# A change to a kernel

A Trainium2 kernel in raw Bass. Each change is traced through the code before it is run; then its result is given, and at the end why.

## The inputs

From the reference program:

~~~python
D_MODEL = 1024
BATCH = 1
SEQ = 512
DEPTH = 1
GRID_W = 64
N_MEM = 256
EPS = 1e-6
Q_BLOCK = 128
NA_HEADS = 8
NA_HEAD_DIM = 64
NA_WIN_R = 8
NA_WIN_C = 16
MLA_HEADS = 8
MLA_NOPE = 64
MLA_ROPE = 32
MLA_V = 64
MLA_Q_RANK = 384
MLA_KV_RANK = 256
ROPE_BASE = 10000.0
MEM_HEADS = 4
MEM_HEAD_DIM = 128
N_EXPERTS = 16
EC_FACTOR = 2
EXPERT_FF = 1024
NA_W = NA_HEADS * NA_HEAD_DIM
MLA_W = MLA_HEADS * MLA_V
MEM_W = MEM_HEADS * MEM_HEAD_DIM
N_BRANCH = 3
IN_SIZES = [NA_W, NA_W, NA_W, MLA_Q_RANK, MLA_KV_RANK, MLA_ROPE, MEM_W, N_BRANCH * D_MODEL]
IN_COLS = int(sum(IN_SIZES))
IN_SPLITS = [int(v) for v in np.cumsum(IN_SIZES)[:-1]]
kernel_name = 'hybrid_na_mla_mem_ec_block'
_drawn_inputs = setup_inputs
def setup_inputs(seed: int = 0) -> dict:
    key = jax.random.key(seed)
    ks = jax.random.split(key, 24)
    L = DEPTH
    nrm = lambda k, shape: jax.random.normal(k, shape, jnp.float32)
    w = lambda k, shape, fan_in: nrm(k, shape) * (fan_in ** -0.5)
    gain = lambda k, shape: 1.0 + 0.05 * nrm(k, shape)
    return {
        'x': nrm(ks[0], (BATCH, SEQ, D_MODEL)),
        'mem': nrm(ks[1], (BATCH, N_MEM, D_MODEL)),
        'g_mix': gain(ks[2], (L, D_MODEL)),
        'w_in': w(ks[3], (L, D_MODEL, IN_COLS), D_MODEL),
        'na_rpb': 0.1 * nrm(ks[4], (L, NA_HEADS, 2 * NA_WIN_R - 1, 2 * NA_WIN_C - 1)),
        'mla_q_norm': gain(ks[5], (L, MLA_Q_RANK)),
        'w_mla_uq': w(ks[6], (L, MLA_Q_RANK, MLA_HEADS * (MLA_NOPE + MLA_ROPE)), MLA_Q_RANK),
        'mla_kv_norm': gain(ks[7], (L, MLA_KV_RANK)),
        'w_mla_ukv': w(ks[8], (L, MLA_KV_RANK, MLA_HEADS * (MLA_NOPE + MLA_V)), MLA_KV_RANK),
        'g_mem': gain(ks[9], (L, D_MODEL)),
        'w_mem_kv': w(ks[10], (L, D_MODEL, 2 * MEM_W), D_MODEL),
        'w_o_na': w(ks[11], (L, NA_W, D_MODEL), NA_W),
        'w_o_mla': w(ks[12], (L, MLA_W, D_MODEL), MLA_W),
        'w_o_mem': w(ks[13], (L, MEM_W, D_MODEL), MEM_W),
        'w_out': w(ks[14], (L, D_MODEL, D_MODEL), D_MODEL),
        'g_ffn': gain(ks[15], (L, D_MODEL)),
        'w_router': w(ks[16], (L, D_MODEL, N_EXPERTS), D_MODEL),
        'b_router': 0.01 * nrm(ks[17], (L, N_EXPERTS)),
        'w_gate': w(ks[18], (L, N_EXPERTS, D_MODEL, EXPERT_FF), D_MODEL),
        'w_up': w(ks[19], (L, N_EXPERTS, D_MODEL, EXPERT_FF), D_MODEL),
        'w_down': w(ks[20], (L, N_EXPERTS, EXPERT_FF, D_MODEL), EXPERT_FF),
        'g_final': gain(ks[21], (D_MODEL,)),
    }
def setup_inputs(seed=0):
    import zlib
    import numpy as np
    out = dict(_drawn_inputs(seed))
    spreads = {}
    factors = {'g_mix': 3.988,
     'na_rpb': 4.811,
     'mla_q_norm': 8.0,
     'mla_kv_norm': 8.0,
     'g_mem': 7.014,
     'b_router': 64.0,
     'g_ffn': 8.0}
    for name, (base, spread) in spreads.items():
        noise = np.random.default_rng([zlib.crc32(name.encode()), seed]).standard_normal(out[name].shape)
        drawn = base * np.exp(spread * noise) if base else spread * noise
        out[name] = __import__('jax').numpy.asarray(drawn.astype(out[name].dtype))
    for name, factor in factors.items():
        out[name] = (out[name] * factor).astype(out[name].dtype)
    return out
~~~

## The kernel

This version passes the check below. Parts that the changes do not touch are left out, as marked.

~~~python
from contextlib import ExitStack
import numpy as np
import concourse.bass as bass
from concourse import mybir
F32 = mybir.dt.float32
F32R = mybir.dt.float32r
U32 = mybir.dt.uint32
ACT = mybir.ActivationFunctionType
ALU = mybir.AluOpType
AX = mybir.AxisListType
P = 128
D = 1024
S = 512
GRID_W = 64
ROWS = S // GRID_W
N_MEM = 256
EPS = 1e-6
NA_HEADS, NA_DIM = 8, 64
WIN_R, WIN_C = 8, 16
MLA_HEADS, NOPE, ROPE, MLA_V = 8, 64, 32, 64
Q_RANK, KV_RANK = 384, 256
ROPE_BASE = 10000.0
MEM_HEADS, MEM_DIM = 4, 128
N_EXP, FF = 16, 1024
CAP = 2 * S // N_EXP
NA_W = NA_HEADS * NA_DIM
MEM_W = MEM_HEADS * MEM_DIM
MLA_QK = NOPE + ROPE
KB = D // P
TB = S // P
MB = N_MEM // P
PAIRS = N_EXP // 2
HALF = D // 2
C_Q, C_K, C_V = 0, NA_W, 2 * NA_W
C_CQ = 3 * NA_W
C_CKV = C_CQ + Q_RANK
C_KR = C_CKV + KV_RANK
C_QM = C_KR + ROPE
C_GATE = C_QM + MEM_W
MASKED = -1.0e30
QUARTERS = 4
NORM_PARTS = 4
LOWEST = -3.0e38
G_MIX, G_MEM, G_Q, G_KV, G_FFN = 0, KB, 2 * KB, 2 * KB + 3, 2 * KB + 5
GAIN_ROWS = 3 * KB + 5
COLS_PER_TILE = P // ROWS
RPB_R, RPB_C = 2 * WIN_R - 1, 2 * WIN_C - 1
TOEP_U = 3 * COLS_PER_TILE
RPB_PITCH, RPB_PAD = 64, 16
RPB_BUF = ROWS * NA_HEADS * ROWS * RPB_PITCH
SLOT_FIRST, SLOT_PREV, SLOT_MID, SLOT_NEXT, SLOT_LAST = range(5)
SLOTS = [(SLOT_FIRST, 0, True, False), (SLOT_PREV, -1, True, False), (SLOT_MID, 0, True, True),
         (SLOT_NEXT, 1, False, True), (SLOT_LAST, 0, False, True)]
def key_tiles(qb):
    return list(range(max(qb - 1, 0), min(qb + 1, TB - 1) + 1))
def table_slots(qb):
    if qb == 0:
        return SLOT_FIRST, SLOT_NEXT - SLOT_FIRST, 2
    if qb == TB - 1:
        return SLOT_PREV, SLOT_LAST - SLOT_PREV, 2
    return SLOT_PREV, 1, 3
def plan():
    jobs, steps = [], []
    def job(src, c0, n, kb):
        jobs.append((src, c0, n, kb))
        return len(jobs) - 1
    def tile(kind, args, j=None):
        steps.append(("tile", kind, args, j, 0))
    def pieces(kind, args, j, n_k, n):
        cuts = list(range(0, n_k, n))
        return ([[("part", kind, args, j, k, k + n)] for k in cuts[:-1]]
                + [[("tile", kind, args, j, cuts[-1])]])
    def weave(phase, numbers, fillers):
        n = 0
        for i, u in enumerate(numbers):
            steps.append(("unit", u, phase))
            end = len(fillers) * (i + 1) // len(numbers)
            for f in fillers[n:end]:
                steps.extend(f)
            n = end
            steps.append(("turn", u, phase))
# ... lines 82 to 109 left out
    woven = []
# ... lines 111 to 119 left out
        woven[-1].append(("end", j))
    behind = 4 * 4
    woven.insert(behind, [("tile", "ssq", ("q",), None, 0)])
    for n in range(7):
        woven[behind + 2 + n].append(("norm", "q", n))
    weave(0, range(na, mem), woven)
    woven = []
    j = job("in", C_CKV, 256, KB)
    for i in range(2):
        woven += pieces("ckv", (i, i), j, KB, 2)
    woven[-1].append(("end", j))
    woven.insert(2, [("rope_load",)])
    woven += [[], [("tile", "ssq", ("kv",), None, 0)], [("norm", "kv", n) for n in range(2)],
              [("norm", "kv", n) for n in range(2, 6)], []]
    weave(0, range(mem, mla + DRAIN), woven)
    j = job("in", C_KR - NOPE, MLA_QK, KB)
    steps.append(("latent", 0, 5))
    tile("kpe", (), j)
    steps.append(("rotate_key",))
    steps.append(("end", j))
    for c in range(2):
        j = job("uq", 4 * MLA_QK * c, 4 * MLA_QK, Q_RANK // P)
        if c == 0:
            j_kv = job("ukv", 0, 1024, KV_RANK // P)
            for i in range(4):
                tile("uq", (i, i), j)
                tile("uk", (i,), j_kv)
            steps.append(("end", j))
    for i in (4, 5):
        tile("uk", (i,), j_kv)
    for i in range(4, 8):
        tile("uq", (i, i - 4), j)
        if i < 6:
            tile("uk", (i + 2,), j_kv)
    woven = [[("tile", "vmla", (t,), j_kv, 0)] for t in range(TB)]
    woven[-1] += [("end", j_kv), ("end", j)]
    weave(1, range(mla, mla + COPY_LAG), woven)
    weave(1, range(mla + COPY_LAG, len(UNITS) + DRAIN), [])
    for n, (br, wo) in enumerate(((0, "o_na"), (2, "o_mem"), (1, "o_mla"))):
        for half in range(2):
            j = job(wo, 512 * half, 512, 4)
            for i in range(4):
                tile("o", (br, i), j)
            steps.append(("end", j))
            for c in range(2):
                j = job("in", C_GATE + br * D + 512 * half + 256 * c, 256, KB)
# ... lines 166 to 186 left out
    for n, st in enumerate(steps):
# ... lines 188 to 196 left out
        if queued and (st[0] == "latent" or st[0] in ("tile", "part") and st[3] == queued[0][1]):
# ... lines 198 to 202 left out
    steps = ordered
    return jobs, steps
def units_of(branch):
    if branch == "mem":
        return [(branch, g, qb, None) for g in range(2) for qb in range(TB)]
    return [(branch, g, qb, hp) for g in range(4) for qb in range(TB) for hp in range(2)]
UNITS, FIRST_UNIT, GROUPS = [], {}, []
# ... lines 210 to 214 left out
NORM_LAG, TURN_LAG, COPY_LAG, VALUE_LAG, OUT_LAG = 1, 2, 3, 4, 5
DRAIN = OUT_LAG
PHASES = [(0, FIRST_UNIT["mla"]), (FIRST_UNIT["mla"], len(UNITS))]
def unit_at(step, lag=0):
    _, i, phase = step
    first, end = PHASES[phase]
    return i - lag if first <= i - lag < end else None
def group_ending(step, lag):
    u = unit_at(step, lag)
    return next((n for n, g in enumerate(GROUPS) if u is not None and g[3] - 1 == u), None)
def copier(u):
    return int(u % 4 == 3)
def copies_until(u, which):
    return sum(copier(v) == which for v in range(u))
def group_of(u):
    return next(n for n, g in enumerate(GROUPS) if g[2] <= u < g[3])
def width_of(branch, qb):
    return P * len(key_tiles(qb)) if branch == "na" else S
def build(nc, ins, out):
    jobs, steps = plan()
    n_jobs = len(jobs)
    acc_of, part_acc, y_acc, bank_of = {}, {}, {}, {}
# ... lines 237 to 239 left out
    for n, st in enumerate(steps):
        if st[0] in ("tile", "part"):
# ... lines 242 to 269 left out
    def uses_until(b, n):
        return sum(bank_of[a] == b for a in range(n))
    acc_at = {}
    for n, st in enumerate(steps):
# ... lines 274 to 277 left out
    n_phase = [y_acc[5] + 2, y_acc[9] + 1]
    with ExitStack() as ctx:
        base = -(-nc.sbuf_base // 64) * 64
        def at(name, shape, off, dt=F32):
            return nc.alloc_sbuf_tensor_at(name, shape, dt, offset=base + off)
        K = 1024
# ... lines 284 to 332 left out
        h_tok = at("h_tok", [P, TB, D], 0)
# ... lines 334 to 339 left out
        R = 176 * K
# ... lines 341 to 350 left out
        down_w = [at(f"down_w{c}", [P, 4, D], off * K) for c, off in enumerate((160, 32))]
# ... lines 352 to 358 left out
        one_hot = at("one_hot", [P, S], 196 * K, F32R)
# ... lines 360 to 363 left out
        SM = 206 * K
# ... lines 365 to 375 left out
        bank = [ctx.enter_context(nc.psum_tensor(f"bank{i}", [P, 512], F32)) for i in range(8)]
        ACC, SC, TR = bank[0:3], bank[3:6], bank[6:8]
        rpb_rows = nc.dram_tensor("rpb_rows", (ROWS, NA_HEADS * ROWS, RPB_PITCH), F32, kind="Internal").ap()
        hn_rows = nc.dram_tensor("hn_rows", (S, D), F32, kind="Internal").ap()
        def sem(name):
            return ctx.enter_context(nc.semaphore(name))
# ... lines 382 to 384 left out
        rope_in, bias_in, resid_in, route_in = (sem(x) for x in ("rope_in", "bias_in", "resid_in", "route_in"))
# ... lines 386 to 390 left out
        acc_done = sem("acc_done")
# ... lines 392 to 394 left out
        latent_ready, rope_ready, kpe_spread = sem("latent_ready"), sem("rope_ready"), sem("kpe_spread")
        score_done, max_done, exp_done, p_ready, t_done = (sem(x) for x in ("score_done", "max_done", "exp_done", "p_ready", "t_done"))
        pt_done = [sem("pt_done_act"), sem("pt_done_dve")]
        silu_ready, gate_used, merged_hi, merged_lo = sem("silu_ready"), sem("gate_used"), sem("merged_hi"), sem("merged_lo")
        dve_seq = sem("dve_seq")
        hsq_done, hsum_ready, hroot_done, hr_ready, hr_stored = (sem(x) for x in ("hsq_done", "hsum_ready", "hroot_done", "hr_ready", "hr_stored"))
        hnt_ps, hnt_ready, routed, tok_ready = sem("hnt_ps"), sem("hnt_ready"), sem("routed"), sem("tok_ready")
        logit_ready, logit_tok, soft_in, soft_exp, aff_ready, aff_ps, top_ready, top_ps, slots_ready = (
            sem(x) for x in ("logit_ready", "logit_tok", "soft_in", "soft_exp", "aff_ready", "aff_ps", "top_ready", "top_ps", "slots_ready"))
        xs_in, xs_tr, xs_t_ready = sem("xs_in"), sem("xs_tr"), sem("xs_t_ready")
        gu_in = [[sem(f"gu_in{i}{c}") for c in range(4)] for i in range(2)]
        down_in = [sem(f"down_in{c}") for c in range(2)]
        chunk_used = sem("chunk_used")
        gate_mm, up_mm, sig_ready, hid_ready, hid_tr, hid_t_ready, down_mm, y_hi_ready, y_ready, hot_ready, comb_ps, summed = (
            sem(x) for x in ("gate_mm", "up_mm", "sig_ready", "hid_ready", "hid_tr", "hid_t_ready", "down_mm", "y_hi_ready", "y_ready",
                             "hot_ready", "comb_ps", "summed"))
        fin_g_in, fin_sq, fin_root, fin_inv, fin_ready, out_done = (sem(x) for x in ("fin_g_in", "fin_sq", "fin_root", "fin_inv", "fin_ready", "out_done"))
        w_src = {"in": ins["w_in"][0], "mem_kv": ins["w_mem_kv"][0], "uq": ins["w_mla_uq"][0],
                 "ukv": ins["w_mla_ukv"][0], "o_na": ins["w_o_na"][0], "o_mla": ins["w_o_mla"][0],
                 "o_mem": ins["w_o_mem"][0], "out": ins["w_out"][0]}
        grid = "(r c) d -> c r d"
        x_dram = ins["x"][0].rearrange(grid, r=ROWS)
        out_dram = out[0].rearrange(grid, r=ROWS)
        def job_shape(j):
            return jobs[j][3], jobs[j][2]
        def w_view(t, j):
            kb, n = job_shape(j)
            return t[:, 0:kb * n].rearrange("p (k n) -> p k n", k=kb)
        def wait_read(eng, n):
            for b in range(3):
                if uses_until(b, n) > 0:
                    eng.wait_ge(acc_free[b], uses_until(b, n))
        def wait_tile_read(eng, a):
            eng.wait_ge(acc_free[bank_of[a]], use_of[a] + 1)
        def wait_acc_bank(eng, a):
            if use_of[a] > 0:
                eng.wait_ge(acc_free[bank_of[a]], use_of[a])
        def quarters(j, q, end):
            n = jobs[j][2] * jobs[j][3] // QUARTERS
            return slice(n * q, n * end)
        def y_part(parts, br, g, hp):
            return parts[{"na": 0, "mla": 1, "mem": 2}[br], 2 * g + hp if br == "mem" else g]
        def probs_out(eng, u, which):
# ... lines 438 to 441 left out
            if u == first and GROUPS[g][:2] == ("mla", 0):
                eng.wait_ge(acc_done, acc_at["vmla", TB - 1] + 1)
            elif u == first and g >= 2:
                eng.wait_ge(acc_done, y_acc[g - 2] + (2 if GROUPS[g - 2][0] == "mem" else 1))
            buf = probs_t[g % 2]
            cols = slice(P * qb, P * qb + P)
            if br == "mem":
                dst = buf[:, :, 0:2, cols]
                src = TR[u % 2][:].rearrange("p (a b n) -> p a b n", a=2, b=2)
            else:
                nk = width_of(br, qb) // P
                dst = buf[:, hp, 0:nk, cols]
                src = TR[u % 2][:, 0:nk * P].rearrange("p (b n) -> p b n", b=nk)
            if which == 0:
                eng.activation(dst, src, ACT.Copy).then_inc(pt_done[0], 1)
            else:
                eng.tensor_copy(dst, src).then_inc(pt_done[1], 1)
        def tok_banks(t):
            return (bank[2], bank[3]) if t % 2 == 0 else (bank[6], bank[7])
        block = ctx.enter_context(nc.Block())
        @block.sync
        def _(sp):
            def load_job(j):
                src, c0, n, kb = jobs[j]
                if j >= 2:
                    sp.wait_ge(w_lo_ready, QUARTERS * (j - 1))
                sp.dma_start(w_view(w_raw[j % 2], j),
                             w_src[src][:, c0:c0 + n].rearrange("(k p) n -> p k n", p=P)).then_inc(raw_in[j % 2], 16)
            for m in range(MB):
                sp.dma_start(mem_tok[:, m, :], ins["mem"][0, P * m:P * m + P, :]).then_inc(mem_in[m], 16)
            load_job(0)
            for row, name, n in ((G_MIX, "g_mix", KB), (G_MEM, "g_mem", KB), (G_Q, "mla_q_norm", 3),
                                 (G_KV, "mla_kv_norm", 2), (G_FFN, "g_ffn", KB)):
                sp.dma_start(gain_rows[row:row + n, :], ins[name][0].rearrange("(k p) -> k p", p=P)).then_inc(gains_in, 16)
            for t in range(TB):
                sp.dma_start(x_tok[:, t, :], x_dram[COLS_PER_TILE * t:COLS_PER_TILE * (t + 1)]).then_inc(x_in[t], 16)
            load_job(1)
            sp.wait_ge(rpb_zeroed, 16)
            for r in range(ROWS):
                src = bass.AP(tensor=ins["na_rpb"].tensor, offset=(WIN_R - 1 - r) * RPB_C,
                              ap=[[RPB_R * RPB_C, NA_HEADS], [RPB_C, ROWS], [1, RPB_C]])
                sp.dma_start(rpb_rows[r, :, RPB_PAD:RPB_PAD + RPB_C].rearrange("(h k) n -> h k n", h=NA_HEADS), src).then_inc(rpb_in, 16)
            load_job(2)
            sp.wait_ge(rpb_in, 16 * ROWS)
            for c in range(COLS_PER_TILE):
                src = bass.AP(tensor=rpb_rows.tensor, offset=RPB_PAD - 1 - c,
                              ap=[[NA_HEADS * ROWS * RPB_PITCH, ROWS], [RPB_PITCH, NA_HEADS * ROWS], [1, TOEP_U]])
                sp.dma_start(toep[ROWS * c:ROWS * (c + 1)].rearrange("p h k u -> p (h k) u"), src).then_inc(toep_in, 16)
                if c == COLS_PER_TILE // 2 - 1:
                    load_job(3)
            sp.dma_start(route_b[:], ins["b_router"][0].partition_broadcast(P)).then_inc(bias_in, 16)
            out_job = next(j for j in range(n_jobs) if jobs[j][0] == "out")
            for j in range(4, n_jobs):
                if j == out_job + 2:
                    sp.wait_ge(acc_done, last_gate + 1)
                    sp.wait_ge(gate_used, 3 * KB)
                    for t in range(TB):
                        sp.dma_start(h_tok[:, t, :], x_dram[COLS_PER_TILE * t:COLS_PER_TILE * (t + 1)]).then_inc(resid_in, 16)
                    sp.dma_start(route_w[:], ins["w_router"][0].rearrange("(k p) e -> p k e", p=P)).then_inc(route_in, 16)
                load_job(j)
            def load_gate_up(e, i, c):
                src = ins[("w_gate", "w_up")[c // 2]][0, e, (c % 2) * 512:(c % 2 + 1) * 512, :]
                sp.dma_start(gu_w[i][c][:], src.rearrange("(k p) n -> p k n", p=P)).then_inc(gu_in[i][c], 16)
            def load_down(e, c):
                src = ins["w_down"][0, e, c * 512:(c + 1) * 512, :]
                sp.dma_start(down_w[c][:], src.rearrange("(k p) n -> p k n", p=P)).then_inc(down_in[c], 16)
            sp.wait_ge(merged_lo, KB)
            for c in range(4):
                load_gate_up(0, 0, c)
            load_down(0, 0)
            load_gate_up(1, 1, 0)
            sp.wait_ge(acc_done, n_acc)
            for t in range(TB):
                sp.wait_ge(hr_ready, t + 1)
# ... lines 516 to 521 left out
            def next_gate_up(j, i, m):
                sp.wait_ge(chunk_used, 6 * j + (3 * i - 5 + m))
                load_gate_up(2 * j + i, i, 2 * m)
                sp.wait_ge((gate_mm, up_mm)[m], 2 * j + (i - 1))
                load_gate_up(2 * j + i, i, 2 * m + 1)
            def next_down(j, i):
                sp.wait_ge(chunk_used, 6 * j + 3 * i)
                load_down(2 * j + i, 0)
                sp.wait_ge(down_mm, 2 * j + i)
                load_down(2 * j + i, 1)
            next_gate_up(1, 0, 0)
            next_gate_up(1, 0, 1)
            next_down(0, 1)
            next_gate_up(1, 1, 0)
            next_gate_up(1, 1, 1)
            next_down(1, 0)
            with sp.Fori(2, PAIRS) as j:
                next_gate_up(j, 0, 0)
                next_down(j - 1, 1)
                next_gate_up(j, 0, 1)
                next_down(j, 0)
                next_gate_up(j, 1, 0)
                next_gate_up(j, 1, 1)
            next_down(PAIRS - 1, 1)
            sp.wait_ge(xs_tr, PAIRS)
            sp.dma_start(fin_g[:], ins["g_final"].partition_broadcast(P)).then_inc(fin_g_in, 16)
            for t in range(TB):
                sp.wait_ge(fin_ready, t + 1)
                sp.dma_start(out_dram[COLS_PER_TILE * t:COLS_PER_TILE * (t + 1)], h_tok[:, t, :]).then_inc(out_done, 16)
            sp.wait_ge(out_done, 16 * TB)
        @block.gpsimd
        def _(pool):
            pool.memset(rpb_zeros[:], 0.0).then_inc(zeros_ready, 1)
            pool.memset(ones[:], 1.0).then_inc(const_ready, 1)
            pool.memset(eps_col[:], EPS).then_inc(const_ready, 1)
            pool.memset(ident[:], 0.0).then_inc(pool_seq, 1)
# ... lines 558 to 581 left out
            pool.wait_ge(exp_done, FIRST_UNIT["mla"])
            pool.wait_ge(acc_done, n_phase[0])
            for h in range(MLA_HEADS):
                pool.tensor_copy(k_mla[NOPE:MLA_QK, h, :], k_pe[NOPE:MLA_QK, :]).then_inc(kpe_spread, 1)
            pool.wait_ge(gate_used, 3 * KB)
            pool.iota(tok_int[:], pattern=[[1, S]], base=0, channel_multiplier=0).then_inc(pool_seq, 1)
# ... lines 588 to 597 left out
        def _(act):
            def split_hi(j, q, end):
                if q == 0:
                    act.wait_ge(raw_in[j % 2], 16 * (j // 2 + 1))
                    if j >= 2:
                        act.wait_ge(acc_done, job_end[j - 2])
                part = quarters(j, q, end)
                act.activation(w_hi[j % 2][:, part], w_raw[j % 2][:, part], ACT.Copy).then_inc(w_hi_ready, end - q)
            def root_table(n):
                act.activation(stat[:, 61 + n:62 + n], eps_col[:], ACT.Sqrt)
            def rms(which):
                tok, loaded, s0, cnt = (mem_tok, mem_in, 0, MB) if which == "mem" else (x_tok, x_in, MB, TB)
                for t in range(cnt):
                    act.wait_ge(loaded[t], 16)
                    if s0 + t > 0:
                        act.wait_ge(sumsq_done, s0 + t)
                    act.activation(junk[:], tok[:, t, :], ACT.Square, accum_out=stat[:, s0 + t:s0 + t + 1]).then_inc(sumsq_done, 1)
                act.wait_ge(sumsq_done, s0 + cnt)
                act.activation(stat[:, 8 + s0:8 + s0 + cnt], stat[:, s0:s0 + cnt], ACT.Sqrt, scale=1.0 / D, bias=eps_col[:]).then_inc(root_done, 1)
# ... lines 617 to 622 left out
            for n, st in enumerate(steps):
                if st[0] == "split":
                    split_hi(*st[1:])
                    continue
                if st[0] == "rms":
                    rms(st[1])
                    continue
                if st[0] == "rope_load":
                    act.wait_ge(max_done, FIRST_UNIT["mem"])
                    act.dma_start(rope_cs[NOPE:MLA_QK, 0, :], ins["rope_cos"]).then_inc(rope_in, 16)
                    act.dma_start(rope_cs[NOPE:MLA_QK, 1, :], ins["rope_sin"]).then_inc(rope_in, 16)
                    continue
                if st[0] == "latent":
                    act.wait_ge(latent_ready, 5)
                    act.wait_ge(acc_done, n_phase[0])
                    for i in range(st[1], st[2]):
                        dst, src = (cq_hi[:, i, :], c_q[:, i, :]) if i < 3 else (ckv_hi[:, i - 3, :], c_kv[:, i - 3, :])
                        act.activation(dst, src, ACT.Copy).then_inc(latent_hi, 1)
                    continue
                if st[0] in ("turn", "route", "part", "rotate_key", "norm"):
                    continue
                if st[0] == "turn_h":
                    kb = st[1]
                    act.wait_ge(hnt_ps, kb + 1)
                    if kb >= 2:
                        act.wait_ge(routed, kb - 1)
                    act.activation(hn_t[kb % 2][:], TR[kb % 2][:], ACT.Copy, scale=gain_t[:, G_FFN + kb:G_FFN + kb + 1]).then_inc(hnt_ready, 1)
                    continue
                if st[0] == "unit":
# ... lines 652 to 672 left out
                    if g is not None:
                        br = GROUPS[g][0]
                        for hp in range(2 if br == "mem" else 1):
                            a = y_acc[g] + hp
                            act.wait_ge(acc_done, a + 1)
                            act.activation(y_part(y_hi, br, GROUPS[g][1], hp)[:], ACC[bank_of[a]][:], ACT.Copy).then_inc(hi_done, 1)
                            n_hi += 1
# ... lines 680 to 692 left out
                if (kind, args) == ("uk", (0,)):
                    act.wait_ge(acc_done, n_phase[0])
                if (kind, args) == ("vmla", (0,)):
                    wait_read(act, acc_at["uq", MLA_HEADS - 1, 3] + 1)
                act.wait_ge(acc_done, a + 1)
                if kind in ("memT", "nT"):
                    kb, = args
# ... lines 700 to 720 left out
                elif kind in ("cq", "ckv"):
                    i = args[0]
                    if kind == "ckv":
                        act.wait_ge(acc_done, acc_at["ssq", "q"] + 1)
                    act.activation(square[i][:], ps[:], ACT.Square).then_inc(sq_ready, 1)
                    dst = c_q if kind == "cq" else c_kv
# ... lines 727 to 732 left out
                elif kind == "kpe":
                    act.activation(k_pe[NOPE:MLA_QK, :], ps[NOPE:MLA_QK, :], ACT.Copy, scale=MLA_QK ** -0.5).then_inc(acc_free[bank_of[a]], 1)
                elif kind == "uq":
                    act.activation(q_mla[0:NOPE, args[0], :], ps[0:NOPE, :], ACT.Copy).then_inc(hi_done, 1)
                    n_hi += 1
                elif kind == "uk":
                    act.activation(k_mla[0:NOPE, args[0], :], ps[0:NOPE, :], ACT.Copy, scale=MLA_QK ** -0.5).then_inc(acc_free[bank_of[a]], 1)
                elif kind == "vmla":
                    act.activation(v_mla[:, args[0], :], ps[:], ACT.Copy).then_inc(acc_free[bank_of[a]], 1)
# ... lines 742 to 761 left out
            act.wait_ge(routed, KB)
            act.activation(logit_t[:], bank[3][0:N_EXP, :], ACT.Copy).then_inc(logit_ready, 1)
            act.wait_ge(soft_in, 1)
            act.activation(aff[:], aff[:], ACT.Exp).then_inc(soft_exp, 1)
            with act.Fori(0, PAIRS) as j:
                for i in range(2):
                    e = 2 * j + i
                    act.wait_ge(gate_mm, e + 1)
                    act.activation(silu_s[:], bank[0][:], ACT.Sigmoid).then_inc(sig_ready, 1)
                    act.wait_ge(hid_tr, e + 1)
                    act.activation(hidden_t[:], bank[5][:].rearrange("p (c n) -> p c n", c=4), ACT.Copy).then_inc(hid_t_ready, 1)
                    act.wait_ge(down_mm, e + 1)
                    act.activation(ye_hi[:], bank[4][:], ACT.Copy, scale=slot_gain[:, bass.ds(e, 1)]).then_inc(y_hi_ready, 1)
            root_table(2)
            for t in range(TB):
                act.wait_ge(summed, 2 * TB * (N_EXP - 1) + 2 * (t + 1))
                act.activation(junk_b[:], h_tok[:, t, :], ACT.Square, accum_out=stat[:, 32 + t:33 + t]).then_inc(fin_sq, 1)
                act.wait_ge(fin_sq, t + 1)
                act.activation(stat[:, 36 + t:37 + t], stat[:, 32 + t:33 + t], ACT.Sqrt, scale=1.0 / D, bias=eps_col[:]).then_inc(fin_root, 1)
        @block.tensor
        def _(pe):
# ... lines 783 to 785 left out
            def passes(n_k, ps, lhs, rhs, k0=0, end=None):
                for k in range(k0, n_k if end is None else end):
                    (l_hi, l_lo), (r_hi, r_lo) = lhs(k), rhs(k)
                    pe.matmul(ps, l_hi, r_hi, start=(k == 0), stop=False)
                    pe.matmul(ps, l_hi, r_lo, start=False, stop=False)
                    last = pe.matmul(ps, l_lo, r_hi, start=False, stop=(k == n_k - 1))
                if end is None:
                    last.then_inc(acc_done, 1)
# ... lines 794 to 811 left out
            def turn(u):
                pe.wait_ge(p_ready, u + 1)
                if u >= 2:
                    pe.wait_ge(pt_done[copier(u - 2)], copies_until(u - 1, copier(u - 2)))
                for j in range(width_of(UNITS[u][0], UNITS[u][2]) // P):
                    last = pe.transpose(TR[u % 2][:, P * j:P * j + P], probs[u % 3][:, P * j:P * j + P], ident[:])
                last.then_inc(t_done, 1)
            def values(u):
# ... lines 820 to 827 left out
                if br == "mem":
                    for hp in range(2):
                        wait_acc_bank(pe, a + hp)
                        for m in range(MB):
                            last = pe.matmul(ACC[bank_of[a + hp]][:], v_mem[:, m, P * (2 * g + hp):P * (2 * g + hp) + P], buf[:, hp, m, :],
                                             start=(m == 0), stop=(m == MB - 1))
                        last.then_inc(acc_done, 1)
                    return
                if qb == 0:
# ... lines 837 to 846 left out
                if qb == TB - 1:
                    last.then_inc(acc_done, 1)
            for n, st in enumerate(steps):
                if st[0] in ("split", "rms", "latent", "rotate_key", "norm", "rope_load"):
# ... lines 851 to 860 left out
                if st[0] == "route":
                    kb = st[1]
                    pe.wait_ge(route_in, 16)
                    pe.wait_ge(hnt_ready, kb + 1)
                    pe.matmul(bank[3][0:N_EXP, :], route_w[:, kb, :], hn_t[kb % 2][:], start=(kb == 0), stop=(kb == KB - 1)).then_inc(routed, 1)
                    continue
                if st[0] == "unit":
                    u = unit_at(st)
                    if u is not None:
# ... lines 870 to 876 left out
                        if u >= FIRST_UNIT["mla"] and u == GROUPS[group_of(u)][2]:
                            h = 2 * UNITS[u][1] + 1
                            wait_read(pe, max(acc_at["uq", h, h % 4], acc_at["uk", h]) + 1)
                        scores(u)
                    continue
# ... lines 882 to 898 left out
                def w_cols(c0, c):
                    return lambda k: (wh[:, k, c0:c0 + c], wl[:, k, c0:c0 + c])
                if kind in ("memT", "nT"):
# ... lines 902 to 904 left out
                    for t in range(cnt):
                        last = pe.transpose(ps[:, P * t:P * t + P], tok[:, t, P * kb:P * kb + P], ident[:])
                    last.then_inc(acc_done, 1)
                    continue
                if kind == "ssq":
                    cnt = 3 if args[0] == "q" else 2
                    pe.wait_ge(sq_ready, 3 if args[0] == "q" else 5)
                    for i in range(cnt):
                        last = pe.matmul(ps[:], ones[:], square[i][:], start=(i == 0), stop=(i == cnt - 1))
                    last.then_inc(acc_done, 1)
                    continue
                nt = lambda k: (nt_hi[:, k, :], nt_lo[:, k, :])
# ... lines 917 to 966 left out
            last.then_inc(aff_ps, 1)
            pe.wait_ge(top_ready, 2)
            pe.transpose(bank[3][:, 0:N_EXP], top_v[:], ident[0:N_EXP, 0:N_EXP])
            pe.transpose(bank[3][:, N_EXP:2 * N_EXP], top_f[:], ident[0:N_EXP, 0:N_EXP]).then_inc(top_ps, 1)
            def turn_rows():
                for kb in range(KB):
                    last = pe.transpose(bank[6 + kb // 4][:, P * (kb % 4):P * (kb % 4) + P], xs_cur[:, P * kb:P * kb + P], ident[:])
                last.then_inc(xs_tr, 1)
            def send(e, tiles):
                for t in tiles:
                    if t == 0:
                        pe.wait_ge(y_ready, e + 1)
                    if t >= 2:
                        pe.wait_ge(summed, 2 * TB * e + 2 * (t - 1))
                    for hf in range(2):
                        rows = slice(CAP * hf, CAP * hf + CAP)
                        for part, y in enumerate((ye_hi, ye_lo)):
                            last = pe.matmul(tok_banks(t)[hf][:], one_hot[rows, P * t:P * t + P], y[rows, :],
                                             start=(part == 0), stop=(part == 1))
                    last.then_inc(comb_ps, 1)
            def pair(j, first=False, more=True):
                pe.wait_ge(xs_t_ready, j + 1)
                for i in range(2):
                    e = 2 * j + i
                    rows = slice(CAP * i, CAP * i + CAP)
                    before = not (first and i == 0)
                    for m in range(2):
                        for c in range(2):
                            pe.wait_ge(gu_in[i][2 * m + c], 16 * (j + 1))
                            for k in range(4):
                                for hf in range(2):
                                    last = pe.matmul(bank[m][CAP * hf:CAP * hf + CAP, :], xs_t[:, 4 * c + k, rows],
                                                     gu_w[i][2 * m + c][:, k, HALF * hf:HALF * hf + HALF],
                                                     start=(c == 0 and k == 0), stop=(c == 1 and k == 3))
                            if c == 0:
                                last.then_inc(chunk_used, 1)
                            if before and m == 1 and c == 0:
                                send(e - 1, (2, 3))
                        last.then_inc((gate_mm, up_mm)[m], 1)
                        if before and m == 0:
                            send(e - 1, (0, 1))
                    pe.wait_ge(hid_ready, e + 1)
                    for c in range(4):
                        last = pe.transpose(bank[5][:, P * c:P * c + P], hidden[:, P * c:P * c + P], ident[:])
                    last.then_inc(hid_tr, 1)
                    if i == 1 and more:
                        pe.wait_ge(xs_in, 16 * (j + 2))
                        turn_rows()
                    pe.wait_ge(hid_t_ready, e + 1)
                    for c in range(2):
                        pe.wait_ge(down_in[c], 16 * (e + 1))
                        for k in range(4):
                            for hf in range(2):
                                last = pe.matmul(bank[4][CAP * hf:CAP * hf + CAP, :], hidden_t[:, k, CAP * c:CAP * c + CAP],
                                                 down_w[c][:, k, HALF * hf:HALF * hf + HALF],
                                                 start=(c == 0 and k == 0), stop=(c == 1 and k == 3))
                        if c == 0:
                            last.then_inc(chunk_used, 1)
                    last.then_inc(down_mm, 1)
            pe.wait_ge(xs_in, 16)
            turn_rows()
            pair(0, first=True)
            with pe.Fori(1, PAIRS - 1) as j:
                pair(j)
            pair(PAIRS - 1, more=False)
            send(N_EXP - 1, range(TB))
        @block.vector
        def _(dve):
            chain = [0]
            def link(ins_):
                chain[0] += 1
                ins_.then_inc(dve_seq, 1)
                dve.wait_ge(dve_seq, chain[0])
            def split_lo(j, q, end):
                dve.wait_ge(w_hi_ready, QUARTERS * j + end)
                part = quarters(j, q, end)
                dve.tensor_tensor(w_lo[j % 2][:, part], w_raw[j % 2][:, part],
                                  w_hi[j % 2][:, part].bitcast(F32), ALU.subtract).then_inc(w_lo_ready, end - q)
            def inverse(r):
                link(dve.reciprocal(r, r))
# ... lines 1047 to 1049 left out
            def scale_rows(which):
                tok, s0, cnt = (mem_tok, 0, MB) if which == "mem" else (x_tok, MB, TB)
                dve.wait_ge(root_done, 1 if which == "mem" else 2)
                inverse(stat[:, 8 + s0:8 + s0 + cnt])
                for t in range(cnt):
                    dve.tensor_scalar(tok[:, t, :], tok[:, t, :], stat[:, 8 + s0 + t:9 + s0 + t], None, ALU.mult).then_inc(xn_ready, 1)
            n_hi = n_gate = 0
            def minus_hi(dst, ps, hi):
                return dve.tensor_tensor(dst, ps, hi.bitcast(F32), ALU.subtract)
            def norm(which, n):
                a = acc_at["ssq", which]
                dve.wait_ge(acc_free[bank_of[a]], use_of[a] + 1)
                if n < NORM_PARTS:
                    w = S // NORM_PARTS
                    cols = slice(w * n, w * n + w)
                    link(dve.reciprocal(rms_root[:, cols], rms_root[:, cols]))
                    return
                c, g0 = (c_q, G_Q) if which == "q" else (c_kv, G_KV)
                i = n - NORM_PARTS
                dve.scalar_tensor_tensor(c[:, i, :], c[:, i, :], gain_t[:, g0 + i:g0 + i + 1], rms_root[:],
                                         ALU.mult, ALU.mult).then_inc(latent_ready, 1)
            def rotate(dst, src, cos, sin):
                swap = [16 * (q // 16) + (q % 16 + 8) % 16 for q in range(32)]
                rows = slice(NOPE, MLA_QK)
                link(dve.stream_shuffle(rope_b[rows, :], src, swap))
                link(dve.tensor_tensor(rope_b[rows, :], rope_b[rows, :], sin, ALU.mult))
                link(dve.tensor_tensor(rope_a[rows, :], src, cos, ALU.mult))
                return dve.tensor_tensor(dst, rope_a[rows, :], rope_b[rows, :], ALU.add)
            for n, st in enumerate(steps):
# ... lines 1079 to 1085 left out
                    continue
                if st[0] == "latent":
                    for i in range(st[1], st[2]):
                        dve.wait_ge(latent_hi, i + 1)
                        dst, hi, src = ((cq_lo, cq_hi, c_q), (ckv_lo, ckv_hi, c_kv))[i // 3]
                        k = i % 3
                        dve.tensor_tensor(dst[:, k, :], src[:, k, :], hi[:, k, :].bitcast(F32), ALU.subtract).then_inc(latent_ready, 1)
                    continue
                if st[0] == "norm":
                    norm(*st[1:])
                    continue
                if st[0] == "rotate_key":
                    dve.wait_ge(rope_in, 32)
                    dve.wait_ge(acc_free[bank_of[acc_at["kpe",]]], use_of[acc_at["kpe",]] + 1)
                    rotate(k_pe[NOPE:MLA_QK, :], k_pe[NOPE:MLA_QK, :], rope_cs[NOPE:MLA_QK, 0, :], rope_cs[NOPE:MLA_QK, 1, :]).then_inc(rope_ready, 1)
                    dve.wait_ge(rope_ready, 1)
                    continue
                if st[0] == "unit":
                    u = unit_at(st, COPY_LAG)
                    if u is not None and copier(u) == 1:
                        probs_out(dve, u, 1)
                    u = unit_at(st)
                    if u is not None:
                        br, g, qb, hp = UNITS[u]
                        dve.wait_ge(score_done, u + 1)
# ... lines 1111 to 1145 left out
                ps = ACC[bank_of[a]]
                if kind in ("memT", "nT"):
                    kb, = args
                    n_hi += 1
                    dve.wait_ge(hi_done, n_hi)
                    if kind == "memT":
                        dst, src, hi, g0 = memt_lo[:, kb, :], ps[:, 0:N_MEM], memt_hi[:, kb, :], G_MEM
                    else:
                        dst, src, hi, g0 = nt_lo[:, kb, :], ps[:], nt_hi[:, kb, :], G_MIX
                    dve.scalar_tensor_tensor(dst, src, gain_t[:, g0 + kb:g0 + kb + 1], hi.bitcast(F32),
                                             ALU.mult, ALU.subtract).then_inc(acc_free[bank_of[a]], 1)
                elif kind == "uq":
                    n_hi += 1
                    dve.wait_ge(hi_done, n_hi)
                    rotate(q_mla[NOPE:MLA_QK, args[0], :], ps[NOPE:MLA_QK, :], rope_cs[NOPE:MLA_QK, 0, :],
                           rope_cs[NOPE:MLA_QK, 1, :]).then_inc(acc_free[bank_of[a]], 1)
                    dve.wait_ge(acc_free[bank_of[a]], use_of[a] + 1)
                elif kind == "gate":
                    br_n, d, _ = args
                    i = n_gate % 4
                    dve.wait_ge(acc_free[bank_of[a]], use_of[a] + 1)
                    if br_n == 0:
                        dve.tensor_tensor(merged[:, d, :], branch_o[i][:], gate_s[n_gate % 2][:], ALU.mult).then_inc(gate_used, 1)
                    else:
                        link(dve.tensor_tensor(branch_o[i][:], branch_o[i][:], gate_s[n_gate % 2][:], ALU.mult))
                        dve.tensor_tensor(merged[:, d, :], merged[:, d, :], branch_o[i][:], ALU.add).then_inc(gate_used, 1)
                    n_gate += 1
                    dve.wait_ge(gate_used, n_gate)
# ... lines 1174 to 1176 left out
                elif kind == "out":
                    t, c = args
                    dve.wait_ge(acc_done, a + 1)
                    dve.wait_ge(resid_in, 16 * TB)
                    cols = slice(256 * c, 256 * c + 256)
                    dve.tensor_tensor(h_tok[:, t, cols], ps[:, 0:256], h_tok[:, t, cols], ALU.add).then_inc(acc_free[bank_of[a]], 1)
            dve.wait_ge(hsq_done, 4 * TB)
            dve.tensor_reduce(stat[:, 16:16 + TB], h_part[:], AX.X, ALU.add).then_inc(hsum_ready, 1)
            dve.wait_ge(hroot_done, 1)
            inverse(stat[:, 20:20 + TB])
            for t in range(TB):
                dve.tensor_scalar(hr_tok[:, t, :], h_tok[:, t, :], stat[:, 20 + t:21 + t], None, ALU.mult).then_inc(hr_ready, 1)
            dve.wait_ge(bias_in, 16)
            dve.wait_ge(logit_tok, 1)
# ... lines 1191 to 1194 left out
            link(dve.tensor_reduce(row_stat[:, 0, :], aff[:], AX.X, ALU.max))
            dve.tensor_tensor(aff[:], aff[:], row_stat[:, 0, :].unsqueeze(2).broadcast_to([P, TB, N_EXP]), ALU.subtract).then_inc(soft_in, 1)
            dve.wait_ge(soft_exp, 1)
            link(dve.tensor_reduce(row_stat[:, 1, :], aff[:], AX.X, ALU.add))
            link(dve.reciprocal(row_stat[:, 2, :], row_stat[:, 1, :]))
            dve.tensor_tensor(aff[:], aff[:], row_stat[:, 2, :].unsqueeze(2).broadcast_to([P, TB, N_EXP]), ALU.mult).then_inc(aff_ready, 1)
            dve.wait_ge(aff_ps, 1)
            for r in range(CAP // 8):
# ... lines 1203 to 1216 left out
            dve.tensor_copy(slot_gain[:], bank[3][:, 0:N_EXP])
            link(dve.tensor_copy(slot_id[:], bank[3][:, N_EXP:2 * N_EXP]))
            def gained_rows():
                for b in range(2):
                    g4 = gain_t[:, G_FFN + 4 * b:G_FFN + 4 * b + 4].unsqueeze(2).broadcast_to([P, 4, P])
                    last = dve.tensor_tensor(xs_t[:, 4 * b:4 * b + 4, :], bank[6 + b][:].rearrange("p (k n) -> p k n", k=4), g4, ALU.mult)
                last.then_inc(xs_t_ready, 1)
            def add_rows(e):
                for t in range(TB):
                    dve.wait_ge(comb_ps, TB * e + (t + 1))
                    for hf in range(2):
                        cols = slice(HALF * hf, HALF * hf + HALF)
                        dve.tensor_tensor(h_tok[:, t, cols], tok_banks(t)[hf][:], h_tok[:, t, cols], ALU.add).then_inc(summed, 1)
            def pair(j, first=False, more=True):
                for i in range(2):
                    e = 2 * j + i
                    dve.wait_ge(sig_ready, e + 1)
                    dve.tensor_tensor(hidden[:], silu_s[:], bank[0][:], ALU.mult).then_inc(silu_ready, 1)
                    if not (first and i == 0):
                        add_rows(e - 1)
                    dve.wait_ge(silu_ready, e + 1)
                    dve.wait_ge(up_mm, e + 1)
                    dve.tensor_tensor(hidden[:], hidden[:], bank[1][:], ALU.mult).then_inc(hid_ready, 1)
                    dve.tensor_scalar(one_hot[:], tok_row[:], slot_id[:, bass.ds(e, 1)], None, ALU.is_equal).then_inc(hot_ready, 1)
                    if i == 1 and more:
                        dve.wait_ge(xs_tr, j + 2)
                        gained_rows()
                    dve.wait_ge(y_hi_ready, e + 1)
                    dve.scalar_tensor_tensor(ye_lo[:], bank[4][:], slot_gain[:, bass.ds(e, 1)], ye_hi[:].bitcast(F32),
                                             ALU.mult, ALU.subtract).then_inc(y_ready, 1)
# ... lines 1247 to 1255 left out
            for t in range(TB):
                dve.wait_ge(fin_root, t + 1)
                link(dve.reciprocal(stat[:, 40 + t:41 + t], stat[:, 36 + t:37 + t]))
                dve.scalar_tensor_tensor(h_tok[:, t, :], h_tok[:, t, :], stat[:, 40 + t:41 + t], fin_g[:], ALU.mult, ALU.mult).then_inc(fin_ready, 1)
INPUTS = ["x", "mem", "g_mix", "w_in", "na_rpb", "mla_q_norm", "w_mla_uq", "mla_kv_norm", "w_mla_ukv", "g_mem",
          "w_mem_kv", "w_o_na", "w_o_mla", "w_o_mem", "w_out", "g_ffn", "w_router", "b_router", "w_gate", "w_up",
# ... lines 1262 to 1275 left out
def kernel(**inputs):
# ... lines 1277 to 1282 left out
    for name, a in given.items():
        arrays[f"in_{name}"] = a
        aps[name] = nc.dram_tensor(f"in_{name}", a.shape, mybir.dt.from_np(a.dtype), kind="ExternalInput").ap()
    out = nc.dram_tensor("out", (1, S, D), F32, kind="ExternalOutput").ap()
# ... lines 1287 to 1289 left out
~~~

## The check

Each version is built for the chip and then run in the instruction-level simulator with its race detector on. The run must end, and the outputs must be finite and agree with the reference within bounds. A version can fail by a data race, a semaphore race, a deadlock, NaN or inf, wrong values, a read of memory that it has not written, or a refusal by the build. The simulator fills memory that was never written with NaN and refuses most reads of bytes that still belong to an earlier tile. The race detector takes semaphore waits and drains, with what follows from them, as order. Queue order serves between TensorE's matmuls and transposes, except in the row-tile case below; on another engine it does not order a compute instruction's write after an earlier compute instruction's read, whatever the distance. It also counts as data races, when nothing orders them, two engines on one PSUM bank and 32-partition quadrant, reads included; two matmuls from different row tiles of one tiling mode into one bank and quadrant; and two Pool instructions in which different Q7 cores both read or both write the same 16 partitions, the cores being counted from each operand's start partition. A wait on an engine's compute instruction covers its earlier compute instructions. Most reads of SBUF or PSUM bytes last written under another tensor's name are refused, padding included.

## Change 1, to the kernel above

~~~diff
--- before.py
+++ after.py
@@ -129,28 +129,30 @@
         woven += pieces("ckv", (i, i), j, KB, 2)
     woven[-1].append(("end", j))
     woven.insert(2, [("rope_load",)])
-    woven += [[], [("tile", "ssq", ("kv",), None, 0)], [("norm", "kv", n) for n in range(2)],
-              [("norm", "kv", n) for n in range(2, 6)], []]
+    norms = [("norm", "kv", n) for n in range(NORM_PARTS + 2)]
+    woven += [[("tile", "ssq", ("kv",), None, 0)], norms[:1], norms[1:3], norms[3:] + [("latent", 0, 3)]]
     weave(0, range(mem, mla + DRAIN), woven)
     j = job("in", C_KR - NOPE, MLA_QK, KB)
-    steps.append(("latent", 0, 5))
+    steps.append(("latent", 3, 5))
     tile("kpe", (), j)
-    steps.append(("rotate_key",))
     steps.append(("end", j))
-    for c in range(2):
-        j = job("uq", 4 * MLA_QK * c, 4 * MLA_QK, Q_RANK // P)
-        if c == 0:
-            j_kv = job("ukv", 0, 1024, KV_RANK // P)
-            for i in range(4):
-                tile("uq", (i, i), j)
-                tile("uk", (i,), j_kv)
-            steps.append(("end", j))
+    j = job("uq", 0, 4 * MLA_QK, Q_RANK // P)
+    j_kv = job("ukv", 0, 1024, KV_RANK // P)
+    for n, i in enumerate((0, 1, 0, 1, 2, 2, 3, 3)):
+        if n in (0, 1, 4, 6):
+            tile("uq", (i, i), j)
+        else:
+            tile("uk", (i,), j_kv)
+        if n == 4:
+            steps.append(("rotate_key",))
+    steps.append(("end", j))
+    j = job("uq", 4 * MLA_QK, 4 * MLA_QK, Q_RANK // P)
     for i in (4, 5):
         tile("uk", (i,), j_kv)
     for i in range(4, 8):
         tile("uq", (i, i - 4), j)
-        if i < 6:
-            tile("uk", (i + 2,), j_kv)
+        if i in (5, 7):
+            tile("uk", (6 + i // 7,), j_kv)
     woven = [[("tile", "vmla", (t,), j_kv, 0)] for t in range(TB)]
     woven[-1] += [("end", j_kv), ("end", j)]
     weave(1, range(mla, mla + COPY_LAG), woven)
@@ -404,7 +406,7 @@
         xs_in, xs_tr, xs_t_ready = sem("xs_in"), sem("xs_tr"), sem("xs_t_ready")
         gu_in = [[sem(f"gu_in{i}{c}") for c in range(4)] for i in range(2)]
         down_in = [sem(f"down_in{c}") for c in range(2)]
-        chunk_used = sem("chunk_used")
+        last_half_in, chunk_used = sem("last_half_in"), sem("chunk_used")
         gate_mm, up_mm, sig_ready, hid_ready, hid_tr, hid_t_ready, down_mm, y_hi_ready, y_ready, hot_ready, comb_ps, summed = (
             sem(x) for x in ("gate_mm", "up_mm", "sig_ready", "hid_ready", "hid_tr", "hid_t_ready", "down_mm", "y_hi_ready", "y_ready",
                              "hot_ready", "comb_ps", "summed"))
@@ -456,7 +458,9 @@
                 eng.activation(dst, src, ACT.Copy).then_inc(pt_done[0], 1)
             else:
                 eng.tensor_copy(dst, src).then_inc(pt_done[1], 1)
-        def tok_banks(t):
+        def tok_banks(e, t):
+            if isinstance(e, int) and e == N_EXP - 1 and t >= 2:
+                return (bank[0], bank[1]) if t == 2 else (bank[5], bank[4])
             return (bank[2], bank[3]) if t % 2 == 0 else (bank[6], bank[7])
         block = ctx.enter_context(nc.Block())
         @block.sync
@@ -542,7 +546,12 @@
                 next_down(j, 0)
                 next_gate_up(j, 1, 0)
                 next_gate_up(j, 1, 1)
-            next_down(PAIRS - 1, 1)
+            sp.wait_ge(chunk_used, 3 * (N_EXP - 1))
+            load_down(N_EXP - 1, 0)
+            sp.wait_ge(down_mm, N_EXP - 1)
+            src = ins["w_down"][0, N_EXP - 1, 512:1024, :].rearrange("(k p) n -> p k n", p=P)
+            sp.dma_start(down_w[1][:, 0:2], src[:, 0:2]).then_inc(down_in[1], 16)
+            sp.dma_start(down_w[1][:, 2:4], src[:, 2:4]).then_inc(last_half_in, 16)
             sp.wait_ge(xs_tr, PAIRS)
             sp.dma_start(fin_g[:], ins["g_final"].partition_broadcast(P)).then_inc(fin_g_in, 16)
             for t in range(TB):
@@ -634,7 +643,7 @@
                     continue
                 if st[0] == "latent":
                     act.wait_ge(latent_ready, 5)
-                    act.wait_ge(acc_done, n_phase[0])
+                    act.wait_ge(acc_done, n_phase[0] if st[2] == 5 else y_acc[4] + 2)
                     for i in range(st[1], st[2]):
                         dst, src = (cq_hi[:, i, :], c_q[:, i, :]) if i < 3 else (ckv_hi[:, i - 3, :], c_kv[:, i - 3, :])
                         act.activation(dst, src, ACT.Copy).then_inc(latent_hi, 1)
@@ -976,12 +985,12 @@
                 for t in tiles:
                     if t == 0:
                         pe.wait_ge(y_ready, e + 1)
-                    if t >= 2:
+                    if t >= 2 and tok_banks(e, t) == tok_banks(e, t - 2):
                         pe.wait_ge(summed, 2 * TB * e + 2 * (t - 1))
                     for hf in range(2):
                         rows = slice(CAP * hf, CAP * hf + CAP)
                         for part, y in enumerate((ye_hi, ye_lo)):
-                            last = pe.matmul(tok_banks(t)[hf][:], one_hot[rows, P * t:P * t + P], y[rows, :],
+                            last = pe.matmul(tok_banks(e, t)[hf][:], one_hot[rows, P * t:P * t + P], y[rows, :],
                                              start=(part == 0), stop=(part == 1))
                     last.then_inc(comb_ps, 1)
             def pair(j, first=False, more=True):
@@ -1016,6 +1025,8 @@
                     for c in range(2):
                         pe.wait_ge(down_in[c], 16 * (e + 1))
                         for k in range(4):
+                            if not more and (i, c, k) == (1, 1, 2):
+                                pe.wait_ge(last_half_in, 16)
                             for hf in range(2):
                                 last = pe.matmul(bank[4][CAP * hf:CAP * hf + CAP, :], hidden_t[:, k, CAP * c:CAP * c + CAP],
                                                  down_w[c][:, k, HALF * hf:HALF * hf + HALF],
@@ -1095,7 +1106,6 @@
                     norm(*st[1:])
                     continue
                 if st[0] == "rotate_key":
-                    dve.wait_ge(rope_in, 32)
                     dve.wait_ge(acc_free[bank_of[acc_at["kpe",]]], use_of[acc_at["kpe",]] + 1)
                     rotate(k_pe[NOPE:MLA_QK, :], k_pe[NOPE:MLA_QK, :], rope_cs[NOPE:MLA_QK, 0, :], rope_cs[NOPE:MLA_QK, 1, :]).then_inc(rope_ready, 1)
                     dve.wait_ge(rope_ready, 1)
@@ -1155,6 +1165,8 @@
                     dve.scalar_tensor_tensor(dst, src, gain_t[:, g0 + kb:g0 + kb + 1], hi.bitcast(F32),
                                              ALU.mult, ALU.subtract).then_inc(acc_free[bank_of[a]], 1)
                 elif kind == "uq":
+                    if args[0] == 0:
+                        dve.wait_ge(rope_in, 32)
                     n_hi += 1
                     dve.wait_ge(hi_done, n_hi)
                     rotate(q_mla[NOPE:MLA_QK, args[0], :], ps[NOPE:MLA_QK, :], rope_cs[NOPE:MLA_QK, 0, :],
@@ -1226,7 +1238,7 @@
                     dve.wait_ge(comb_ps, TB * e + (t + 1))
                     for hf in range(2):
                         cols = slice(HALF * hf, HALF * hf + HALF)
-                        dve.tensor_tensor(h_tok[:, t, cols], tok_banks(t)[hf][:], h_tok[:, t, cols], ALU.add).then_inc(summed, 1)
+                        dve.tensor_tensor(h_tok[:, t, cols], tok_banks(e, t)[hf][:], h_tok[:, t, cols], ALU.add).then_inc(summed, 1)
             def pair(j, first=False, more=True):
                 for i in range(2):
                     e = 2 * j + i
~~~

### Trace

1. The diff, in order.
- `plan`, ckv weave: ssq("kv") and the kv norms move to other fillers, and `("latent", 0, 3)` joins the last filler.
- `plan`, after the weave: `("latent", 3, 5)` replaces `("latent", 0, 5)`. `rotate_key` moves behind uq 2, and the uq/uk tiles are reordered.
- Semaphores: `last_half_in` is new.
- `tok_banks(e, t)`: for e = 15, t = 2 uses banks 0, 1 and t = 3 uses banks 5, 4.
- sync: the last `next_down` is unrolled, and its second load becomes two DMAs on `down_in[1]` and `last_half_in`.
- act latent: the first part waits for `y_acc[4] + 2`.
- PE `send`: the `summed` wait becomes conditional. PE `pair`: a wait at (i, c, k) = (1, 1, 2).
- DVE: `rope_in` is waited at uq 0 instead of in `rotate_key`; `add_rows` takes its banks by e.

2. Filler count. Each ckv tile gives cuts 0, 2, 4, 6, so 4 pieces, 8 for two; the inserted `rope_load` makes 9, and the four new entries make 13. The numbers run over mem..mla+4: 8 mem units plus DRAIN 5, so 13. `end = 13*(i+1)//13` puts one filler on each number. ssq falls at i=9, norm 0 at i=10, norms 1, 2 at i=11, and norms 3, 4, 5 plus latent at i=12. Both ckv tiles finish at filler 8, so `sq_ready` 5 is reachable at ssq. No norm is dropped: n runs over 0..5, four reciprocals and two products.

3. Can the first latent deadlock? ACT has `act.wait_ge(latent_ready, 5)`. The q norms give 3 and the kv norms n=4, 5 give 2, all before this latent in DVE's list. DVE then waits `latent_hi` 1, 2, 3, which ACT gives. `latent_ready` becomes 8; the second latent waits 5, already met, then adds `latent_hi` 4, 5 and `latent_ready` 9, 10. The total stays 10, so a PE wait for the full count sees the same end value. That wait is in left-out lines, but uq 0 is still the first consumer in step order.

4. Is the relaxed wait enough for the buffers under `cq_hi` and `cq_lo`? Their offsets are left out. Group 5 ends at unit mem+7; its values are issued at lag 4, in number mem+11. ACT's output copy, at lag 5 by the constant `OUT_LAG`, falls in number mem+12, and it contains `act.wait_ge(acc_done, a + 1)` for both hp, up to `y_acc[5] + 2`. That equals `n_phase[0]`. The filler follows the unit step, so if g there is taken with `OUT_LAG` (line left out), ACT already holds the old, stronger order. DVE's `cq_lo` writes inherit it through `latent_hi`. Even on the weaker wait, group 4's probabilities have been read. The k=3, 4 part keeps `n_phase[0]`, and uq/uk evacuations come after it.

5. Splits. The visible condition flushes queued splits at a latent, and now two latents exist. At the first, a queued split can only belong to a job whose turn has come: uq0 needs `acc_done >= job_end` of ckv, which ended at filler 8. Job creation order is still kr, uq0, ukv, uq1, so buffer parity and `QUARTERS * (j - 1)` are unchanged. The body of that reordering is partly left out; nothing printed makes an early flush wait on a later step.

6. Tile order, by hand over (0,1,0,1,2,2,3,3): uq0, uq1, uk0, uk1, uq2, rotate, uk2, uq3, uk3. Then uk4, uk5, uq4, uq5, uk6, uq6, uq7, uk7: `6 + 5//7` = 6, `6 + 7//7` = 7. All eight heads appear once each. uq4..7 use columns `i - 4` of the second job and `acc_at["uq", h, h % 4]` still exists. PE's group start takes `max(uq, uk) + 1`: group 3 has h=7 and the max is now uk7, covered. `wait_read(act, acc_at["uq", 7, 3] + 1)` before vmla no longer includes uk7. uk7 is evacuated by ACT alone into `k_mla`, and its PE operands are finished by the vmla wait `acc_done, a + 1`. This closes. The bank assignment is left out; it is rebuilt from the new steps along with `use_of`.

7. Does rotation read `rope_cs` too early? uq 0 precedes `rotate_key` in DVE's order and waits `rope_in` 32 before `rotate`. Its `rope_a` and `rope_b` are then protected: each uq waits its own `acc_free` after the final add, and the key waits `rope_ready` 1. kpe's `acc_free` count may be exceeded when rotate_key reaches it, but later increments on that bank follow PE's wait on the earlier one, so kpe's evacuation is included. `k_pe` lives longer; Pool's spreading was already asynchronous to the uq/uk evacuations. Pool's wait on `rope_ready` is not printed; no uq or uk step seen waits for the spread, so no cycle appears.

8. Final down weights. `chunk_used` 3*15 = 45 equals the old 6*7+3. `load_down(15, 0)` is unchanged. After `down_mm` 15, PE has finished expert 14's reads of `down_w[1]`. The first DMA writes k = 0, 1 and takes `down_in[1]` from 240 to 256; the 240 had been awaited by PE before `down_mm` 15, so two DMAs never mix on that semaphore. The second writes k = 2, 3 on its own semaphore. PE waits 256, runs k=0, 1, then at `(1, 1, 2)` with `more=False` waits 16. Only pair 7 has `more=False`, and only i=1 matches. Shapes are [128, 2, 1024] on both sides. The Trainium skill's DMA page asks for one semaphore per in-flight transfer, which holds here.

9. New banks in `send(15, range(4))`. t=0 waits `y_ready` 16 and writes banks 2, 3; t=1 writes 6, 7. These are free because DVE's `add_rows(14)` and the earlier row reads precede y_ready. t=2 writes banks 0, 1 with no `summed` wait. Bank 0's readers are ACT's sigmoid, which DVE awaited by `sig_ready`, and DVE's first product; bank 1's is the second product. All lie before `y_ready`.

10. t=3 writes banks 5, 4. Bank 5 was read by ACT into `hidden_t`, and PE waited `hid_t_ready` 16 before down. Bank 4 was read by ACT (`y_hi_ready`, awaited by DVE) and by DVE in the very instruction that raises `y_ready`. No reader remains in either bank. While DVE adds t=0..2, PE writes other banks, so the skill's PSUM collision rule on bank and quadrant is respected.

11. Row tiles. hf=0 uses rows 0..63 into banks 0 and 5, hf=1 rows 64..127 into banks 1 and 4; one bank never gets both. Earlier writers of those banks finished before `y_ready`. `start=(part == 0)` restarts the group on the bank.

12. Do writer and reader pick the same banks? PE's `send(N_EXP - 1, ...)` passes int 15. In pair 7 `send(e - 1)` passes 13 and 14, which fall to the old banks, and loop values are not ints. DVE's final call is left out; `add_rows(N_EXP - 1)` in Python int form would match. A comparison of tuples of the same handles is true by identity, so the old `summed` wait stays elsewhere; for 15 the handles are different objects. An unneeded wait would do no harm anyway: DVE adds t=0 as soon as `comb_ps` allows.

13. Weighing. No printed line gives a fault. What remains open is unseen: offsets of `cq_hi`, the bank planner, DVE's last call. The riskiest new access is the unguarded write of banks 0, 1, 4, 5 at expert 15, closed by `pe.wait_ge(y_ready, e + 1)` after DVE's and ACT's last reads. The early `cq_hi` write is next, closed by ACT's wait for group 5's outputs. The forecast is that the version passes.

Verdict before the run: it passes the check (chance of passing: 85 in 100).

### Result

The version passed the check.

## Why change 1 passed

A near version failed with a semaphore race:

~~~text
SemaphoreRace: PE (I-5603) waits for semaphore $181 down_in1 >= 256, which can be met by SP (I-432) (incremented it to 256) and also by SP (I-433) (incremented it to 272): on hardware the wait may pass after either.
~~~

From that version to this one (the hunks that bear on the fault; 3 others are left out):

~~~diff
--- before.py
+++ after.py
@@ -405,5 +407,5 @@
         gu_in = [[sem(f"gu_in{i}{c}") for c in range(4)] for i in range(2)]
         down_in = [sem(f"down_in{c}") for c in range(2)]
-        chunk_used = sem("chunk_used")
+        last_half_in, chunk_used = sem("last_half_in"), sem("chunk_used")
         gate_mm, up_mm, sig_ready, hid_ready, hid_tr, hid_t_ready, down_mm, y_hi_ready, y_ready, hot_ready, comb_ps, summed = (
             sem(x) for x in ("gate_mm", "up_mm", "sig_ready", "hid_ready", "hid_tr", "hid_t_ready", "down_mm", "y_hi_ready", "y_ready",
@@ -549,6 +551,6 @@
             sp.wait_ge(down_mm, N_EXP - 1)
             src = ins["w_down"][0, N_EXP - 1, 512:1024, :].rearrange("(k p) n -> p k n", p=P)
-            for half in (slice(0, 2), slice(2, 4)):
-                sp.dma_start(down_w[1][:, half], src[:, half]).then_inc(down_in[1], 16)
+            sp.dma_start(down_w[1][:, 0:2], src[:, 0:2]).then_inc(down_in[1], 16)
+            sp.dma_start(down_w[1][:, 2:4], src[:, 2:4]).then_inc(last_half_in, 16)
             sp.wait_ge(xs_tr, PAIRS)
             sp.dma_start(fin_g[:], ins["g_final"].partition_broadcast(P)).then_inc(fin_g_in, 16)
@@ -1025,5 +1027,5 @@
                         for k in range(4):
                             if not more and (i, c, k) == (1, 1, 2):
-                                pe.wait_ge(down_in[c], 16 * (e + 2))
+                                pe.wait_ge(last_half_in, 16)
                             for hf in range(2):
                                 last = pe.matmul(bank[4][CAP * hf:CAP * hf + CAP, :], hidden_t[:, k, CAP * c:CAP * c + CAP],
~~~

The easiest place to break was the last `down_w[1]` load, now two DMAs that are in flight together. The first raises `down_in[1]` from 240 to 256, and PE's `pe.wait_ge(down_in[c], 16 * (e + 1))` with e = 15 waits for 256. The second counts on its own semaphore, `.then_inc(last_half_in, 16)`, and PE waits `pe.wait_ge(last_half_in, 16)` before k = 2. Each wait therefore has one DMA that can meet it.

The near version sent both halves to `down_in[1]` in a loop and waited `16 * (e + 2)`, or 272, before k = 2. The message names the pair: SP (I-432) brings the count to 256 and SP (I-433) to 272, and PE (I-5603) waiting for 256 can be met by either. The rule comes from the message. The Trainium skill's DMA page supports it: engines finish independently, so a second DMA's early increments can fill the first one's count. It asks for one semaphore per in-flight slot.

The earlier sharing of `down_in[1]` was safe because `sp.wait_ge(down_mm, N_EXP - 1)` puts PE's wait for 240 before the new loads.

The new banks at expert 15 hold because `y_ready` follows the last reads of banks 0, 1, 4 and 5.

The trace in hindsight. The forecast was right. Step 8 decided it: it counted 240 to 256 and put the second half "on its own semaphore", the point on which the near version failed. Steps 9 to 11 close the new PSUM banks by `y_ready`. Steps 4, 5, 7 and 12 rested partly on left-out lines: the offsets and the output step, the reordering of splits, Pool's `rope_ready` wait, and DVE's last `add_rows` call. The pass settles these doubts for the simulator's check only; a chip run is not run.

To carry over. When one load is split into two DMAs in flight together, check that a wait for one of them alone cannot be met by the other. A shared semaphore with a higher count for the second half leaves the first wait ambiguous.
